# A change to a kernel

A Trainium2 kernel in raw Bass. Each change is traced through the code before it is run; then its result is given, and at the end why.

## The inputs

From the reference program:

~~~python
D_MODEL = 1024
BATCH = 1
SEQ = 512
DEPTH = 2
HEAD_DIM = 64
N_HEADS_A = D_MODEL // HEAD_DIM
WIDTH_A = N_HEADS_A * HEAD_DIM
N_Q_HEADS_B = D_MODEL // HEAD_DIM
N_KV_HEADS_B = 4
GROUP_B = N_Q_HEADS_B // N_KV_HEADS_B
WIDTH_B = N_Q_HEADS_B * HEAD_DIM
KV_WIDTH_B = N_KV_HEADS_B * HEAD_DIM
WINDOW = 128
Q_BLOCK = 128
ROT_DIM = HEAD_DIM // 4
ROPE_THETA = 500000.0
EPS = 1e-6
N_A_LAYERS = DEPTH // 2
N_B_LAYERS = DEPTH - N_A_LAYERS
DEPTH_2 = 1
D_MIX = D_MODEL
HG_HEADS = 4
HG_DK = 128
HG_DV = 128
HG_WIDTH = HG_HEADS * HG_DV
HG_CHUNK = 64
SA_HEADS = 4
SA_HEAD_DIM = 64
SA_WIDTH = SA_HEADS * SA_HEAD_DIM
IDX_HEADS = 8
IDX_DIM = 32
IDX_TOPK_MAX = 256
IDX_TOPK_DIV = 4
CV_WIDTH = D_MIX - HG_WIDTH - SA_WIDTH
CV_WIDTH_FILTER = 31
D_FF = 4 * D_MODEL
N_MOD = 6
NEG_BIG = -1e30
TINY = 1e-30
D_IN = sum(IN_SIZES)
_drawn_inputs = setup_inputs
def setup_inputs(seed=0):
    out = dict(first_inputs(seed))
    for name, value in second_inputs(seed + 1).items():
        if name != "x":
            out[name + "_2"] = value
    return out
def setup_inputs(seed=0):
    import zlib
    import numpy as np
    out = dict(_drawn_inputs(seed))
    spreads = {}
    factors = {'norm_a_g': 7.429,
     'b_forget': 4.405,
     'qnorm_a_g': 8.0,
     'knorm_a_g': 8.0,
     'kv_norm_g': 8.0,
     'knorm_b_g': 8.0,
     'norm_b_g': 8.0,
     'qnorm_b_g': 8.0,
     'sinks': 64.0,
     'norm_mix_w_2': 31.368,
     'hg_onorm_w_2': 64.0,
     'cv_b_2': 200.0,
     'cv_ln_w_2': 200.0,
     'cv_ln_b_2': 200.0,
     'ada_b_2': 7.212,
     'norm_mlp_w_2': 8.0,
     'cv_w_2': 12.502,
     'mlp_w1_2': 7.846,
     'mlp_w2_2': 7.245}
    for name, (base, spread) in spreads.items():
        noise = np.random.default_rng([zlib.crc32(name.encode()), seed]).standard_normal(out[name].shape)
        drawn = base * np.exp(spread * noise) if base else spread * noise
        out[name] = __import__('jax').numpy.asarray(drawn.astype(out[name].dtype))
    for name, factor in factors.items():
        out[name] = (out[name] * factor).astype(out[name].dtype)
    return out
~~~

## The kernel

This version passes the check below. Parts that the changes do not touch are left out, as marked.

~~~python
import math
import numpy as np
import concourse.bass as bass
from concourse import mybir
from contextlib import ExitStack
D = 1024
SEQ = 512
P = 128
KT = D // P
NQ = SEQ // P
DH = 64
WIDTH_A = 1024
# ... lines 13 to 16 left out
NEG = -1e30
HUGE = 3e38
# ... lines 19 to 22 left out
VEC = {}
# ... lines 24 to 65 left out
def wait(eng, sem, value):
    if not isinstance(value, int) or value > 0:
        eng.wait_ge(sem, value)
# ... lines 69 to 73 left out
AFTER.update({"h_gT": ("a_sq0", 8), "h_a0": ("a_sq1", 8), "h_early": ("a_wide", 10), "h_raw1": ("a_raw1", 8), "h_raw2": ("a_vraw", 8), "h_raw3": ("b_zraw", 8),
              "h_vturn": ("a_vturn", 8), "h_v": ("a_v", 8), "h_sum": ("b_rsum", 8), "h_products": ("b_scores", 32),
              "h_aT": ("b_exps", 64), "h_x": ("b_pT", 32), "h_exp": ("b_share", 8),
              "h_o": ("b_o", 16), "h_k": ("b_cos", 8), "h_state": ("b_negmax", 16), "h_meansq": ("b_spread", 8),
# ... lines 78 to 81 left out
for _n, _key in enumerate(("a", "kv", "mix", "mlp", "f")):
# ... lines 83 to 86 left out
                  for x, counter in (("log", "f_ln"), ("rooted", "f_raw"), ("spread", "c_ready"))})
    AFTER.update({f"half_{_key}": ("bk_done", 2 + 2 * _by) for _ in range(1) if _n > 1})
for _n, _key in enumerate(("a", "kv", "b", "mix", "mlp", "f")):
# ... lines 90 to 96 stand in the diff
    def __init__(self, eng, sem):
        self.eng, self.sem, self.base, self.here, self.i, self.per = eng, sem, 0, 0, 0, 0
    def __call__(self, *instructions):
        for ins in instructions:
            ins.then_inc(self.sem, 1)
            self.here += 1
        self.eng.wait_ge(self.sem, self.i * self.per + (self.base + self.here))
def repeated(eng, turns, body, link=None, first=0):
    start = link.here if link else 0
    body(first)
    if turns - first > 1:
        if link:
            per = link.here - start
# ... lines 110 to 123 left out
def build(nc, a, out):
    f32, f32r, bf16, i32, u16 = (mybir.dt.float32, mybir.dt.float32r, mybir.dt.bfloat16, mybir.dt.int32,
                                 mybir.dt.uint16)
    ALU, ACT, AX = mybir.AluOpType, mybir.ActivationFunctionType, mybir.AxisListType
    ctx = ExitStack()
    with ctx:
        def sb(name, shape, dt=f32):
            return ctx.enter_context(nc.sbuf_tensor(name, shape, dt))
        sems = {}
        def sem(name):
            counter, base = AFTER.get(name, (name, 0))
            if counter not in sems:
                sems[counter] = ctx.enter_context(nc.semaphore(counter))
            return sems[counter]
# ... lines 138 to 141 left out
        xT = sb("xT", [P, KT, SEQ])
        hi1, lo1 = sb("hi1", [P, KT, SEQ], f32r), sb("lo1", [P, KT, SEQ], f32r)
        hi2, lo2 = sb("hi2", [P, KT, SEQ], f32r), sb("lo2", [P, KT, SEQ], f32r)
# ... lines 145 to 152 stand in the diff
        turnm = sb("turnm", [P, P])
        epsc = sb("epsc", [P, 1])
        vecT = sb("vecT", [P, N_VEC])
        sq = sb("sq", [P, 2, SEQ])
        rms = sb("rms", [P, 2, SEQ])
        stat = sb("stat", [P, 2, 8, 4])
        modT = sb("modT", [P, 48])
        gainm = sb("gainm", [P, 16])
        modsum = sb("modsum", [P, 48])
        cth = sb("cth", [P, KT])
        cact = sb("cact", [P, KT])
        iwp = sb("iwp", [P, NQ, 8])
        best = sb("best", [P, 2, 8])
        sa = sb("sa", [P, 2, 4, 2, NQ])
        bs = sb("bs", [P, 2, 6, 2, NQ])
        bq = sb("bq", [P, 2, 4, 2, NQ])
        negsink = sb("negsink", [P, 16])
        dec = sb("dec", [P, 2, NQ])
        level = sb("level", [P, 7, 64], mybir.dt.uint8)
        early_ctx = ExitStack()
        def early(name, shape, dt=f32):
            return early_ctx.enter_context(nc.sbuf_tensor(name, shape, dt))
        adaw = early("adaw", [P, 2, KT, P])
        scr = early("scr", [P, 4096])
        cs = early("cs", [P, 2, SEQ])
        rinv = early("rinv", [P, 2, SEQ])
        tmp = early("tmp", [P, 2, SEQ])
        qraw, kraw, vraw = early("qraw", [P, SEQ]), early("kraw", [P, SEQ]), early("vraw", [P, SEQ])
        zraw, th = early("zraw", [P, SEQ]), early("th", [P, SEQ])
        qkv = early("qkv", [P, 3 * SEQ])
# ... lines 183 to 189 stand in the diff
        sumH = sb("sumH", [P, 3, 4, 2 * P], f32r)
        sb("beside_copies", [P, D])
        pieceH, pieceL = sb("pieceH", [P, PIECES, 4, P], f32r), sb("pieceL", [P, PIECES, 4, P], f32r)
# ... lines 193 to 199 stand in the diff
        tapT = vecT[:, VEC["taps"]:VEC["taps"] + 62]
        invf = vecT[:, VEC["inv_freq"]:VEC["inv_freq"] + 1]
        cosb, sinb = cs[:, 0, :], cs[:, 1, :]
        logits = scr[:, 0:1280]
        probs = scr[:, 1280:2560]
        probsT = scr[:, 2560:3840]
        qn, kn = qkv[:, 0:SEQ], qkv[:, SEQ:2 * SEQ]
        vp = qkv[:, 2 * SEQ:3 * SEQ].rearrange("p (q c) -> p q c", q=NQ)
        fz = kd[0:16, :, :]
        c_dram = nc.dram_tensor("c_dram", [16, SEQ], f32).ap()
        ca_dram = nc.dram_tensor("ca_dram", [1, D], f32).ap()
        allowed = qkv[:, 0:SEQ]
        iqT = cs
        ik4 = qraw
# ... lines 214 to 223 stand in the diff
        sel = flat[:, 0:1280]
        sqT, skT, svT = cbias, kd[:, 0:2, :], [vraw[:, :], zraw[:, :]]
        svp = vb[:, :, :, :].rearrange("p a b c -> p (a b c)").rearrange("p (q d) -> p q d", q=NQ)
        ca, cb, cth2 = [rms[:, 1, :], rinv[:, 1, :]], tmp, sq
        TAPS = 30
        cx = scr[:, 3072:4096].rearrange("p (c s) -> p c s", c=2)
# ... lines 230 to 232 left out
        zsig, hmean = [scr[:, at:at + SEQ] for at in (1920, 2432)]
        csq = cbias
        hq = qkv[:, SEQ:2 * SEQ]
        keT = scr[:, 1408:1792].rearrange("p (c k) -> p c k", c=3)
# ... lines 237 to 243 left out
        S = [ctx.enter_context(nc.psum_tensor(f"S{n}", [P, SEQ], f32)) for n in range(2)]
        T = [ctx.enter_context(nc.psum_tensor(f"T{n}", [P, SEQ], f32)) for n in range(2)]
# ... lines 246 to 258 left out
        piece_lo_v, piece_lo_g = sem("piece_lo_v"), sem("piece_lo_g")
# ... lines 260 to 296 left out
        A_ROUND = [[(3, 0, 4 * P)], [(2, 0, 3 * P)], [(1, 0, 2 * P), (0, 2 * P, P)]]
        A_BLOCKS = [[(3, 0), (3, 1), (3, 2), (3, 3)], [(2, 0), (2, 1), (2, 2)], [(1, 0), (1, 1), (0, 0)]]
        def unit_a(m, j):
            return Unit(UA + j if m == 0 else UA - 1 + 4 * m + j)
# ... lines 301 to 306 stand in the diff
        def unit_z(n):
            return Unit(UB + (2 * n + 2 if n < 7 else 15))
        def raised(t):
            return kd[:, 2 - 2 * (t % 2), :], kd[:, 3 - 2 * (t % 2), :]
# ... lines 311 to 314 left out
        def power(m):
            return S[0][:, :] if m == 1 else S[1][:, POWER_AT[m]:POWER_AT[m] + SEQ // m]
        def half_of(p):
            bank = T[1][:, p * 256:p * 256 + 256] if p < 2 else [S[0], T[1]][p % 2][:, 0:256]
# ... lines 319 to 326 left out
        def _(sp):
# ... lines 328 to 346 left out
            sp.dma_start(posi[:, :], a["positions"].rearrange("(a s) -> a s", a=1).partition_broadcast(P)
                         ).then_inc(sem("pos_here"), 16)
            repeated(sp, 6, pair_a, first=1)
            def load_cactb(dst):
                sp.dma_start(dst, ca_dram.partition_broadcast(P)).then_inc(sem("cactb_here"), 16)
            sp.wait_ge(sem("ca_stored"), 16)
# ... lines 353 to 383 left out
            at = 2
# ... lines 385 to 420 left out
            def pair_split(q):
                sp.wait_ge(*mark("piece_sum", 3 * q + 3))
                sp.wait_ge(*mark("piece_lo_g", 4 * q + 4))
            def load_pair(q):
                for n in range(2):
                    here = w_here[n] if q % 2 else sem(f"pair_here{n}")
                    sp.dma_start(pair_home(q)[:, n], a["weights"][UL + 34 + 2 * (q - 4) + n].rearrange("p (k n) -> p k n", k=KT)
                                 ).then_inc(here, 16)
# ... lines 429 to 481 left out
        def _(pool):
# ... lines 483 to 488 left out
                                ALU.subtract).then_inc(w_lo, 1)
            def split_next(u):
                if u.n + AHEAD < NU:
# ... lines 492 to 497 stand in the diff
            for n in range(4):
                split_next(Unit(UKV, n))
# ... lines 500 to 554 left out
            def low_of(q, i, home):
                pool.wait_ge(*mark("piece_hi", 7 * q + i + 1))
                g.tensor_tensor(pieceL[:, piece(q, i)], home, pieceH[:, piece(q, i)].bitcast(f32), ALU.subtract).then_inc(piece_lo_g, 1)
            def third_sum(q):
                raw = pair_home(q)
                pair_raw(pool, q)
                wait(pool, *mark("piece_lo_g", 4 * q - 1))
# ... lines 562 to 605 left out
        mm = nc.tensor.matmul
        FIRST, SECOND = range(KT // 2), range(KT // 2, KT)
        v, s = nc.vector, nc.scalar
        def rsqrt_scalar(link, which, scale, taken, done, mean=None):
            mean = rms[:, which, :] if mean is None else mean
            link(s.activation(rinv[:, which, :], N[:, :], ACT.Ln, bias=epsc[:, 0:1], scale=scale))
            s.activation(mean, N[:, :], ACT.Identity, bias=epsc[:, 0:1], scale=scale).then_inc(taken, 1)
            link(s.activation(rinv[:, which, :], rinv[:, which, :], ACT.Exp, scale=-0.5))
            s.activation(sq[:, which, :], rinv[:, which, :], ACT.Square).then_inc(done, 1)
        def rsqrt_vector(link, which, mean=None, root=None):
# ... lines 616 to 624 left out
        def square(act, key, k, x_ready, before=0):
# ... lines 626 to 628 left out
            s.activation((T if key == "mlp" else S)[k % 2][:, :] if k < KT - 1 else sq[:, 1, :], xT[:, k, :], ACT.Square).then_inc(sem(f"sq_{key}"), 1)
        n_log, n_mean, n_half, n_root = [stat[:, 0, 4 + n, :] for n in range(4)]
        def norm_scalar(act, key):
            act.wait_ge(sem(f"total_{key}"), 1 + since(f"total_{key}"))
            s.activation(n_log, N[:, 0:NQ], ACT.Ln, bias=epsc[:, 0:1], scale=1.0 / D).then_inc(sem(f"log_{key}"), 1)
            act.wait_ge(sem(f"log_{key}"), 1 + since(f"log_{key}"))
            s.activation(n_log, n_log, ACT.Exp, scale=-0.5).then_inc(sem(f"root_{key}"), 1)
# ... lines 636 to 639 left out
        def norm_high(act, key, tiles=range(KT)):
            _, _, shift, H, L = NORMS[key]
            for k in tiles:
                act.wait_ge(sem(f"h32_{key}"), k + 1 + since(f"h32_{key}"))
                bias = 0.0 if shift is None else modT[:, shift + k:shift + k + 1]
                s.activation(H[:, k, :], row_home(key, k), ACT.Identity, bias=bias).then_inc(sem(f"hhi_{key}"), 1)
# ... lines 646 to 651 left out
        def half_square(act, key, n, h, x_ready, before=0):
            act.wait_ge(x_ready, before + n + 1 + 2 * h)
            s.activation(sq[:, n - 6, HALF[h]], xT[:, n, HALF[h]], ACT.Square).then_inc(sem(f"sq_{key}"), 1)
        def half_scalar(act, key, h):
            part = n_log[:, 2 * h:2 * h + 2]
            act.wait_ge(sem(f"total_{key}"), 1 + h + since(f"total_{key}"))
            s.activation(part, N[:, 2 * h:2 * h + 2], ACT.Ln, bias=epsc[:, 0:1], scale=1.0 / D).then_inc(sem(f"log_{key}"), 1)
            act.wait_ge(sem(f"log_{key}"), 1 + h + since(f"log_{key}"))
            s.activation(part, part, ACT.Exp, scale=-0.5).then_inc(sem(f"root_{key}"), 1)
        def last_squares(act, key, x_ready, before=0):
# ... lines 662 to 665 left out
        def scaled_high(act, key, k):
            table, gain, _, H, _ = NORMS[key]
            s.activation(H[:, k, :], xT[:, k, :], ACT.Copy, scale=table[:, gain + k:gain + k + 1]).then_inc(sem(f"hhi_{key}"), 1)
# ... lines 669 to 711 left out
        def half_root(dve, link, key, h):
            half, root, x, mean = [t[:, 2 * h:2 * h + 2] for t in (n_half, n_root, n_log, n_mean)]
# ... lines 714 to 735 left out
        def half_vector(dve, link, ph, unit, gate, key, between=None):
# ... lines 737 to 767 left out
        def last_units(pe, ua, ub, H, L, frees, key):
            def half(n, h, part=range(KT)):
                u = [ua, ub][n]
                if part[0] == 0 and h == 0:
                    pe.wait_ge(w_lo, u.n + 1)
                    pe.wait_ge(*frees[n])
                home = (LATE[key][n] if h else G[u.bank])[:, HALF[h]]
                for k in part:
                    whi, wlo = wH[:, u.slot, k, :], wL[:, u.slot, k, :]
                    mm(home, whi, H[:, k, HALF[h]], start=(k == 0), stop=False)
                    mm(home, whi, L[:, k, HALF[h]], start=False, stop=False)
                    last = mm(home, wlo, H[:, k, HALF[h]], start=False, stop=(k == KT - 1))
                if part[-1] == KT - 1:
                    last.then_inc(gemm_done if h else sem(f"half_{key}"), 1)
# ... lines 782 to 872 left out
        def silu_scalar_1(act, link, ph, n, z, th):
            link(s.activation(th, z, ACT.Abs))
            link(s.activation(th, th, ACT.Exp, scale=-1.0))
            s.activation(th, th, ACT.Ln, bias=1.0).then_inc(sem(f"{ph}_softplus"), 1)
# ... lines 877 to 880 left out
        def silu_scalar_2(act, ph, n, th):
            act.wait_ge(sem(f"{ph}_logsig"), n + 1 + since(f"{ph}_logsig"))
            s.activation(th, th, ACT.Exp).then_inc(sem(f"{ph}_sigmoid"), 1)
# ... lines 884 to 924 left out
        def gated_high(act, ph, t, H):
            act.wait_ge(sem(f"{ph}_gated"), t + 1 + since(f"{ph}_gated"))
            s.activation(H[:, bass.ds(t, 1), :], og[:, :].unsqueeze(1), ACT.Copy).then_inc(sem(f"{ph}_gated_hi"), 1)
# ... lines 928 to 955 left out
        def ada_block(dve, b, fresh=None, copy=cactb):
# ... lines 957 to 961 left out
            v.tensor_tensor_reduce(out=home, in0=home, in1=copy, scale=1.0, scalar=0.0,
                                   op0=ALU.mult, op1=ALU.add, accum_out=modsum[:, b.n:b.n + 1]).then_inc(sem("ada_summed"), 1)
        def scores_a(pe, n, r):
            pe.wait_ge(sem("a_qk"), 2 * n + 2)
            wait(pe, sem("a_logits"), 8 * n + 2 * r)
# ... lines 967 to 988 stand in the diff
            slot = ring[:, turn % 2 * 1024:turn % 2 * 1024 + 1024]
            done = 8 * n + 2 * r
            for h in range(2):
                for q, at, w in A_ROUND[r]:
                    done += 1
                    act.wait_ge(sem("a_logits"), done)
                    part = slot[:, h * 512 + at:h * 512 + at + w]
                    s.activation(part, part, ACT.Exp, bias=sa[:, n % 2, LOW, h, q:q + 1], scale=-1.0,
                                 accum_out=sa[:, n % 2, ASUM, h, q:q + 1]).then_inc(sem("a_exps"), 1)
        def turn_a(pe, n, r):
            turn = 3 * n + r
            slot = ring[:, turn % 2 * 1024:turn % 2 * 1024 + 1024]
            for h in range(2):
                pe.wait_ge(sem("a_exps"), 8 * n + 2 * r + (h + 1) * len(A_ROUND[r]))
                wait(pe, sem("a_pT_out"), 2 * turn + h - 1)
# ... lines 1004 to 1009 left out
        def take_turned_a(act, n, r):
            turn = 3 * n + r
            slot = ringT[:, turn % 2 * 1024:turn % 2 * 1024 + 1024]
            w = len(A_BLOCKS[r]) * P
            for h in range(2):
                act.wait_ge(sem("a_pT"), 2 * turn + h + 1)
                wait(act, sem("a_o"), turn - 1)
                s.activation(slot[:, h * 512:h * 512 + w], T[h][:, 0:w], ACT.Copy).then_inc(sem("a_pT_out"), 1)
        def mix_a(pe, n, r):
            turn = 3 * n + r
# ... lines 1020 to 1022 left out
            pe.wait_ge(sem("a_pT_out"), 2 * turn + 2)
# ... lines 1024 to 1028 left out
        def shares_a(dve, n):
            dve.wait_ge(sem("a_exps"), 8 * n + 8)
            v.reciprocal(sa[:, n % 2, ASHARE], sa[:, n % 2, ASUM]).then_inc(sem("a_share"), 1)
# ... lines 1032 to 1054 left out
        def scores_c(pe, k):
# ... lines 1056 to 1058 left out
            for i, (q, at, w) in enumerate(A_ROUND[r]):
                for h in range(2):
                    if i == 0 and k:
                        pe.wait_ge(sem("a_logits"), 64 + C_DONE[k - 1] + (h + 1) * (C_DONE[k] - C_DONE[k - 1]) // 2)
                    lo, hi = h * DH, (h + 1) * DH
                    last = mm(S[h][:, at:at + w], sqT[lo:hi, t, q * P:(q + 1) * P], skT[lo:hi, t, 0:w], start=(i == 0),
                              stop=(i == len(A_ROUND[r]) - 1))
                    if i == len(A_ROUND[r]) - 1:
                        last.then_inc(sem("a_scores"), 1)
        def logits_c(dve, k):
            t, r = C_TURNS[k]
            for h in range(2):
                dve.wait_ge(sem("a_scores"), 48 + 2 * k + h + 1)
                dve.wait_ge(sem("a_pT"), 45 + 2 * k + h)
                for q, at, w in A_ROUND[r]:
                    v.memset(sa[:, t, AFREE, h, q:q + 1], 0.0)
                    v.tensor_tensor_reduce(out=slot_c(k)[:, h * 512 + at:h * 512 + at + w], in0=S[h][:, at:at + w],
                                           in1=sel[:, A_AT[q]:A_AT[q] + w], scale=-1.0, scalar=HUGE, op0=ALU.add, op1=ALU.min,
                                           accum_out=sa[:, t, LOW, h, q:q + 1]).then_inc(sem("a_logits"), 1)
        def exps_c(act, k):
            t, r = C_TURNS[k]
            done = 64 + C_DONE[k]
            for h in range(2):
                for q, at, w in A_ROUND[r]:
# ... lines 1083 to 1085 left out
                    s.activation(part, part, ACT.Exp, bias=sa[:, t, LOW, h, q:q + 1], scale=-1.0,
                                 accum_out=sa[:, t, ASUM, h, q:q + 1]).then_inc(sem("a_exps"), 1)
        def turn_c(pe, k):
            t, r = C_TURNS[k]
            for h in range(2):
                pe.wait_ge(sem("a_exps"), 64 + C_DONE[k] + (h + 1) * len(A_ROUND[r]))
# ... lines 1092 to 1114 left out
        def shares_c(dve, t):
            dve.wait_ge(sem("a_exps"), 64 + C_DONE[5 + t])
            v.reciprocal(sa[:, t, ASHARE], sa[:, t, ASUM]).then_inc(sem("a_share"), 1)
# ... lines 1118 to 1142 left out
        def scale_a(dve, m, j):
# ... lines 1144 to 1147 left out
            v.tensor_tensor(dst[:, :], (S[0] if (m, j) == (0, 1) else G[u.bank])[:, :], root_a, ALU.mult).then_inc(sem(done), 1)
        def take_az(act, link, n):
            act.wait_ge(sem("a_zraw"), n + 1)
# ... lines 1151 to 1194 stand in the diff
                    s.activation(st[:, SINKE, h, :], st[:, NEGM, h, :], ACT.Exp, bias=sinkb[:, 2 * n + h:2 * n + h + 1]
                                 ).then_inc(sem("b_sinke"), 1)
        def shares_b(dve, link, n):
            st = bs[:, n % 2]
            dve.wait_ge(sem("b_sinke"), 2 * n + 2)
            link(v.tensor_tensor(st[:, TOTAL, :, :], st[:, SUM, :, :], st[:, SINKE, :, :], ALU.add))
            v.reciprocal(st[:, SHARE, :, :], st[:, TOTAL, :, :]).then_inc(sem("b_share"), 1)
        B_BLOCKS = [[(0, 0), (1, 0), (1, 1)], [(2, 1), (2, 2), (3, 2), (3, 3)]]
        def turn_b(pe, n, r, h):
# ... lines 1204 to 1210 stand in the diff
            for h in range(2):
                act.wait_ge(sem("b_pT"), 4 * n + 2 * r + h + 1)
                wait(act, sem("b_o"), 2 * n + r)
                s.activation(pbT[:, h * 512:h * 512 + w], T[h][:, 0:w], ACT.Copy).then_inc(sem("b_pT_out"), 1)
        def mix_b(pe, n, r):
# ... lines 1216 to 1218 left out
            for i, (q, kt) in enumerate(B_BLOCKS[r]):
                for h in range(2):
                    last = mm(O[h * DH:(h + 1) * DH, q * P:(q + 1) * P], vb[:, n // 2, kt, :],
                              pbT[:, h * 512 + i * P:h * 512 + (i + 1) * P], start=(q != kt or q == 0), stop=(q == kt))
# ... lines 1223 to 1260 left out
        def take_q(act, m):
# ... lines 1262 to 1266 left out
            s.activation(q_high, G[u.bank][:, :], ACT.Copy, scale=gains[:, 2:3]).then_inc(sem("b_raw"), 1)
        def root_scalar_q(act, link, m):
            st = bq[:, m % 2]
            if m == 0:
                act.wait_ge(sem("b_rsum"), 1)
            else:
                act.wait_ge(sem("b_pT"), 4 * (m - 1) + 2)
# ... lines 1274 to 1276 left out
            s.activation(st[:, SQUARE], st[:, ROOT], ACT.Square).then_inc(sem("b_root"), 1)
        def root_vector_q(dve, link, m):
            st = bq[:, m % 2]
# ... lines 1280 to 1294 left out
        def sin_q(dve, m):
# ... lines 1296 to 1300 left out
            wait(dve, sem("b_scores"), 4 * m)
            v.tensor_tensor(qn[:, :], tmp2[:, 0, :], tmp2[:, 1, :], ALU.add).then_inc(sem("b_q"), 1)
# ... lines 1303 to 1320 left out
        def _(pe):
# ... lines 1322 to 1367 left out
            pe.wait_ge(sem("const_here"), 16 * 4)
            norm_spread(pe, "a")
            gemm_a(0, 1, range(3, KT))
            sum_tensor(pe, "a", 0, 0, mark("meansq_a", 1))
            gemm_a(0, 2, FIRST)
            sum_tensor(pe, "a", 0, 1, mark("a_sum0_taken", 1))
# ... lines 1374 to 1380 stand in the diff
                    gemm_a(n + 1, 0, FIRST if n else range(2, 4))
                scores_a(pe, n, 0)
                if more:
# ... lines 1384 to 1434 left out
            def spread_bk(n):
                pe.wait_ge(sem("bk_root"), 1)
                wait(pe, sem("bk_done"), n)
                for q in range(NQ):
                    for h in range(2):
                        at = 8 * n + 4 * h + q
# ... lines 1441 to 1534 left out
            def index_scores(first, last_):
                for n in range(first, last_):
                    q, lo = 1 + n // 8, 32 * (n % 4)
# ... lines 1538 to 1540 left out
                    mm(index_bank(n)[:, 0:(q + 1) * P], iqT[lo:lo + 32, n % 8 // 4, q * P:(q + 1) * P],
                       ik4[lo:lo + 32, 0:(q + 1) * P], start=True, stop=True, tile_position=(lo, 0)).then_inc(sem("i_scores"), 1)
# ... lines 1543 to 1575 left out
            def product(t, p):
# ... lines 1577 to 1587 left out
                for c in range(NQ):
# ... lines 1589 to 1591 left out
                    for b in range(2):
                        at = slice(c * P + 64 * b, c * P + 64 * b + 64)
# ... lines 1594 to 1664 left out
            def fill(t, k, part=range(KT // 2)):
                half = [4 * (k % 2) + n for n in part]
# ... lines 1667 to 1792 left out
            def product(q, i, home, moving, first, tiles=range(4)):
                at = piece(q, i)
# ... lines 1795 to 1805 left out
            def product_1(q):
                c, p = divmod(q, 4)
                pe.wait_ge(*mark("piece_lo_g", 4 * q + 1))
# ... lines 1809 to 1814 left out
            def product_5(q):
                c, p = divmod(q, 4)
                pe.wait_ge(*mark("piece_lo_v", 3 * q + 1))
# ... lines 1818 to 1821 left out
            def product_6(q, tiles=range(4)):
                c, p = divmod(q, 4)
                pe.wait_ge(*mark("piece_lo_v", 3 * q + 2))
# ... lines 1825 to 1827 left out
            def product_3(q, tiles=range(4)):
                c, p = divmod(q, 4)
                pe.wait_ge(*mark("piece_lo_v", 3 * q + 3))
# ... lines 1831 to 1833 left out
            def product_2(q):
                c, p = divmod(q, 4)
                pe.wait_ge(*mark("piece_lo_g", 4 * q + 2))
# ... lines 1837 to 1839 left out
            def product_7(q):
                c, p = divmod(q, 4)
                pe.wait_ge(*mark("piece_lo_g", 4 * q + 3))
# ... lines 1843 to 1845 left out
            def product_4(q):
                c, p = divmod(q, 4)
                pe.wait_ge(*mark("piece_lo_g", 4 * q + 4))
# ... lines 1849 to 1927 left out
            for q in (2, 3):
                last = nc.tensor.transpose(S[0][:, q * P:(q + 1) * P], n_root[:, q:q + 1].broadcast_to((P, P)), ident[:, :])
            last.then_inc(sem("end_spread"), 1)
        @block.scalar
        def _(act):
# ... lines 1933 to 1938 left out
            def split_next(u):
                if u.n + AHEAD < NU:
                    split_hi(Unit(u.n + AHEAD))
# ... lines 1942 to 1949 stand in the diff
                square(act, "a", k, sem(f"x_here{k // 2}"), x_here - k - 1)
            for k in range(KT):
                act.wait_ge(sem(f"x_here{k // 2}"), 16 if k > 1 else 32)
# ... lines 1953 to 1978 left out
            link(s.activation(fz[:, 1, :], fz[:, 0, :], ACT.Abs, bias=bfg[:, 0:1]))
            square_a(0, 0)
            link(s.activation(fz[:, 2, :], fz[:, 1, :], ACT.Exp, scale=-1.0))
            s.activation(fz[:, 3, :], fz[:, 2, :], ACT.Ln, bias=1.0).then_inc(sem("forget_ln"), 1)
# ... lines 1983 to 1986 left out
            act.dma_start(c_dram, fz[:, 3, :]).then_inc(sem("c_stored"), 16)
            silu_scalar_2(act, "c", 0, cth[:, :])
            root_scalar(act, link, "a", 0, 1)
            def load_c(n):
# ... lines 1991 to 1998 stand in the diff
            act.wait_ge(sem("c_silu"), 1)
            act.dma_start(ca_dram.rearrange("o (p k) -> p (o k)", p=P), cact[:, :]).then_inc(sem("ca_stored"), 16)
            for n in range(8):
# ... lines 2002 to 2050 left out
            def gained_bk(n):
                s.activation(tmp[:, n, :], [qraw, kraw][n][:, :], ACT.Copy, scale=gains[:, 3:4]).then_inc(sem("bk_gained"), 1)
# ... lines 2053 to 2060 left out
            s.activation(k_exp, N[:, 0:16], ACT.Ln, bias=epsc[:, 0:1], scale=1.0 / DH).then_inc(sem("bk_log"), 1)
            act.wait_ge(*mark("bk_log", 1))
            s.activation(k_exp, k_exp, ACT.Exp, scale=-0.5).then_inc(sem("bk_exp"), 1)
# ... lines 2064 to 2115 left out
            def raw(n):
# ... lines 2117 to 2123 left out
                s.activation(places[n][0], (N if n == 2 else G[u.bank])[:, :], ACT.Copy, scale=places[n][1]).then_inc(sem("i_raw"), 1)
# ... lines 2125 to 2132 left out
            def terms(first, last_):
                if first == 0:
                    act.wait_ge(sem("conv_in"), 2)
                    for k in range(2):
                        s.activation(cacc[:, k, :], cx[:, k, :], ACT.Identity, scale=tapT[:, 2 * TAPS + k:2 * TAPS + k + 1],
                                     bias=vecT[:, VEC["cv_b_2"] + k:VEC["cv_b_2"] + k + 1]).then_inc(sem("conv_term"), 1)
# ... lines 2139 to 2143 left out
            def relu_i(first, last_):
                for n in range(first, last_):
                    act.wait_ge(sem("i_scores"), n + 1)
                    bank = I_BANKS[n % 6][:, 0:(n // 8 + 2) * P]
                    s.activation(bank, bank, ACT.Relu, scale=IDX_SCALE).then_inc(sem("i_relu"), 1)
# ... lines 2149 to 2203 left out
            def factor(t):
# ... lines 2205 to 2209 left out
                s.activation(power(1), gl, ACT.Exp).then_inc(sem("h_exp"), 1)
# ... lines 2211 to 2221 left out
            def keys(t):
# ... lines 2223 to 2225 left out
                s.activation(raised(t)[1], klog, ACT.Exp, scale=-1.0).then_inc(sem("h_k"), 1)
# ... lines 2227 to 2368 left out
            def square_f(k, ready):
                if k == 1:
                    act.wait_ge(*mark("piece_lo_g", 4 * PAIRS - 1))
# ... lines 2372 to 2443 left out
            s.activation(end_root, S[0][:, HALF[1]], ACT.Copy).then_inc(sem("end_root"), 1)
        @block.vector
        def _(dve):
# ... lines 2447 to 2496 left out
            def angles(part):
                if part == 0:
                    dve.wait_ge(sem("pos_here"), 16)
# ... lines 2500 to 2505 left out
            def normed_a(m, which, src, dst):
                normed_vector(dve, link, "a", m, which, src, dst, which, mark("a_scores", 6 * m), sem("a_qk"))
# ... lines 2508 to 2514 left out
            dve.wait_ge(sem("const_here"), 16 * 4)
# ... lines 2516 to 2658 left out
            dve.wait_ge(sem("ada_summed"), ADA_OM)
            link(v.tensor_tensor(modT[:, 0:24], modsum[:, 0:24], vecT[:, 0:24], ALU.add))
            link(v.scalar_tensor_tensor(out=gainm[:, 0:8], in0=modT[:, 8:16], scalar=1.0,
# ... lines 2662 to 2668 stand in the diff
                            ALU.mult).then_inc(sem("iw_there"), 1)
            dve.wait_ge(sem("iw_there"), 1)
            v.tensor_copy(sel[:, 0:P], causal)
# ... lines 2672 to 2757 left out
            def joined(t, p):
# ... lines 2759 to 2765 left out
                v.copy_predicated(aT[:, :, :], mask.unsqueeze(1).broadcast_to((P, NQ, 64)), half_of(p)).then_inc(sem("h_aT"), 1)
# ... lines 2767 to 2915 left out
            def low_of(q, i):
                dve.wait_ge(*mark("piece_hi", 7 * q + i + 1))
                v.tensor_tensor(pieceL[:, piece(q, i)], second_bank if i == S2 else first_bank, pieceH[:, piece(q, i)].bitcast(f32),
                                ALU.subtract).then_inc(piece_lo_v, 1)
            def sum_1(q):
                raw = pair_home(q)
                pair_raw(dve, q)
                wait(dve, *mark("piece_lo_v", 3 * q))
# ... lines 2924 to 2927 left out
            def sum_4(q):
                dve.wait_ge(*mark("piece_lo_v", 3 * q + 1))
# ... lines 2930 to 3103 left out
def packed(inputs):
    f32 = np.float32
    half = lambda t: (np.ascontiguousarray(t, f32).view(np.uint32) >> 16).astype(np.uint16)
    rows = lambda t: np.asarray(t, f32).reshape(-1, P).T
    held = {"x": rows(inputs["x"][0].T.reshape(KT, P, SEQ).transpose(0, 2, 1)).reshape(P, KT, SEQ),
# ... lines 3109 to 3112 left out
    held["weights"] = weights
    held["ada"] = np.asarray(inputs["ada_w_2"][0]).T.reshape(48, P, KT, P).transpose(0, 1, 3, 2).reshape(48, P, D)
    vectors = np.zeros((P, N_VEC), f32)
# ... lines 3116 to 3119 left out
    for n, name in enumerate(["qnorm_a_g", "knorm_a_g", "qnorm_b_g", "knorm_b_g"]):
        vectors[:, VEC["gains"] + n] = np.tile(np.asarray(inputs[name]).reshape(DH), 2)
    vectors[:, VEC["sinks"]:VEC["sinks"] + 16] = np.asarray(inputs["sinks"]).reshape(1, 16)
    vectors[0:16, VEC["b_forget"]] = np.asarray(inputs["b_forget"]).reshape(16)
    for p in range(P):
        if p % DH < 16:
# ... lines 3126 to 3132 stand in the diff
        pair[h:h + DH, h:h + DH] = 1.0
        for r in range(8):
            turn[h + 8 + r, h + r] = -1.0
# ... lines 3136 to 3145 stand in the diff
    held["level"] = np.tile(np.stack(levels, 1), (2, 1, 1)).astype(np.uint8)
    return held
def kernel(**inputs):
    import numpy as np
# ... lines 3150 to 3153 left out
    for name, value in packed(inputs).items():
        value = np.ascontiguousarray(value)
# ... lines 3156 to 3161 left out
~~~

## The check

Each version is built for the chip and then run in the instruction-level simulator with its race detector on. The run must end, and the outputs must be finite and agree with the reference within bounds. A version can fail by a data race, a semaphore race, a deadlock, NaN or inf, wrong values, a read of memory that it has not written, or a refusal by the build. The simulator fills memory that was never written with NaN and refuses most reads of bytes that still belong to an earlier tile.

## Change 1, to the kernel above

~~~diff
--- before.py
+++ after.py
@@ -90,7 +90,7 @@
     _by = max(_n - 3, 0)
     AFTER.update({f"{x}_{_key}": (f"norm_{x}", 8 * (max(_n - 2 * (x == "h32"), 0) + _by)) for x in ("h32", "hhi", "lo")})
 AFTER.update({"piece_hi": ("x_here1", 16 - 28), "piece_sum": ("x_here2", 16 - 12), "piece_third": ("x_here3", 16 - 4),
-              "piece_lo_v": ("pos_here", 16 - 12), "piece_lo_g": ("later_here", 32 - 16), "pair_here0": ("ca_stored", 16),
+              "piece_lo_v": ("pos_here", 16 - 12), "piece_lo_g": ("later_here", 16 - 16), "pair_here0": ("ca_stored", 16),
               "pair_here1": ("ik_here", 64), "f_sum": ("const_here", 64 - 16), "f_sum_hi": ("kd_here", 128 - 12),
               "f_sum_lo": ("iw_there", 1 - 12), "x_part": ("angles", 1 - 28), "product_done": ("c_stored", 16 - 28)})
 class Link:
@@ -145,8 +145,7 @@
         w32 = sb("w32", [P, 2, KT, P])
         wH, wL = sb("wH", [P, SLOTS, KT, P], f32r), sb("wL", [P, SLOTS, KT, P], f32r)
         ident = sb("ident", [P, P])
-        identb = sb("identb", [P, P], bf16)
-        band = sb("band", [P, 3, P], bf16)
+        band = sb("band", [P, 2, P])
         ones = sb("ones", [P, P])
         pair1 = sb("pair1", [P, P])
         pair_r = sb("pair_r", [P, P], f32r)
@@ -183,7 +182,7 @@
         sg = early("sg", [P, SEQ])
         og = early("og", [P, SEQ])
         cbias = early("cbias", [P, 2, SEQ])
-        kd = early("kd", [P, 4, SEQ])
+        kd = early("kd", [P, 10, SEQ])
         vb = early("vb", [P, 4, NQ, DH])
         early_ctx.close()
         last_h, last_l = sb("last_h", [P, 4, 2 * P], f32r), sb("last_l", [P, 4, 2 * P], f32r)
@@ -193,7 +192,7 @@
         sumL = sb("sumL", [P, 3, 4, 2 * P], f32r)
         wp = sb("wp", [P, 2, KT, P])
         relu, later_half = sb("relu", [P, SEQ]), sb("later_half", [P, 2 * P])
-        causal = band[:, 0, :]
+        causal, band_row = band[:, 1, :], band[:, :, :].rearrange("p a k -> p (a k)")
         gains = vecT[:, VEC["gains"]:VEC["gains"] + 4]
         bfg = vecT[0:16, VEC["b_forget"]:VEC["b_forget"] + 1]
         sinkb = vecT[:, VEC["sinks"]:VEC["sinks"] + 16]
@@ -214,10 +213,10 @@
         flat = adaw[:, :, :, :].rearrange("p a k n -> p (a k n)")
         adab = flat.rearrange("p (b k) -> p b k", b=2)
         cactb, cactb_a = scr[:, 3072:4096], cbias[:, :, :].rearrange("p a s -> p (a s)")
-        pb, pbT = scr[:, 1024:2048], scr[:, 2048:3072]
+        pbs, pbT = [scr[:, 1024:2048], kd[:, 5:7, :].rearrange("p a s -> p (a s)")], scr[:, 2048:3072]
         ring, ringT = scr[:, 0:2048], scr[:, 2048:4096]
         LOW, ASUM, ASHARE, AFREE = range(4)
-        TOP, NEGM, SUM, SINKE, TOTAL, SHARE = range(6)
+        LEAST, NEGM, SUM, SINKE, TOTAL, SHARE = range(6)
         MEAN, SQUARE, ROOT, MINUS = range(4)
         bk = bq[:, :, :, :, :].rearrange("p a b h q -> p (a b h q)")
         k_exp, k_mean, k_half, k_root = [bk[:, 16 * n:16 * n + 16] for n in range(4)]
@@ -301,6 +300,19 @@
         def unit_az(n):
             return Unit(UA + (4 * n + 6 if n < 7 else 31))
         AT_AT = [0, 512, 896, 1152]
+        BIAS_AT = [896, 1024, 512, 0]
+        def bias_a(n):
+            return kd[:, 5 * (n % 2):5 * (n % 2) + 5, :].rearrange("p a s -> p (a s)").rearrange("p (h c) -> p h c", h=2)
+        def mask_bias(pool, n):
+            g, bias = nc.gpsimd, bias_a(n)
+            masked = causal.unsqueeze(1).broadcast_to((P, 2, P))
+            pool.wait_ge(sem(f"c_here{n % 2}"), 16 * (n // 2 + 1))
+            g.tensor_tensor(bias[:, :, 384:512], bias[:, :, 384:512], masked, ALU.add).then_inc(sem("a_bias"), 1)
+            pool.wait_ge(sem(f"c_again{n % 2}"), 16 * (n // 2 + 1))
+            g.tensor_tensor(bias[:, :, 768:896], bias[:, :, 768:896], masked, ALU.add).then_inc(sem("a_bias"), 1)
+            g.tensor_copy(bias[:, :, 1024:1152], bias[:, :, 0:128])
+            g.tensor_tensor(bias[:, :, 1152:1280], bias[:, :, 128:256], masked, ALU.add)
+            g.tensor_tensor(bias[:, :, 896:1024], bias[:, :, 0:128], masked, ALU.add).then_inc(sem("a_bias"), 1)
         B_ROUND = [[(0, 0, P), (1, P, 2 * P)], [(2, 0, 2 * P), (3, 2 * P, 2 * P)]]
         def unit_q(m):
             return Unit(UB + max(2 * m - 1, 0))
@@ -492,6 +504,9 @@
                     split_lo(Unit(u.n + AHEAD))
             pool.wait_ge(w_lo, AHEAD)
             split_next(Unit(0))
+            pool.wait_ge(sem("const_here"), 16 * 4)
+            for n in range(8):
+                mask_bias(pool, n)
             pool.wait_ge(w_lo, UA + AHEAD + 32)
             for n in range(8):
                 split_next(Unit(UOA, n))
@@ -967,22 +982,21 @@
             for i, (q, at, w) in enumerate(A_ROUND[r]):
                 for h in range(2):
                     lo, hi = h * DH, (h + 1) * DH
-                    mm(S[h][:, at:at + w], qn[lo:hi, q * P:(q + 1) * P], kn[lo:hi, 0:w], start=(i == 0), stop=False)
-            for h in range(2):
-                for i, (q, at, w) in enumerate(A_ROUND[r]):
-                    last = mm(S[h][:, at + w - P:at + w], identb[:, :], causal, start=False, stop=(i == len(A_ROUND[r]) - 1))
-                last.then_inc(sem("a_scores"), 1)
+                    last = mm(S[h][:, at:at + w], qn[lo:hi, q * P:(q + 1) * P], kn[lo:hi, 0:w], start=(i == 0),
+                              stop=(i == len(A_ROUND[r]) - 1))
+                    if i == len(A_ROUND[r]) - 1:
+                        last.then_inc(sem("a_scores"), 1)
         def logits_a(dve, n, r):
             turn = 3 * n + r
             slot = ring[:, turn % 2 * 1024:turn % 2 * 1024 + 1024]
-            dve.wait_ge(sem(f"c_here{n % 2}"), 16 * (n // 2 + 1))
+            dve.wait_ge(sem("a_bias"), 3 * n + r + 1)
             for h in range(2):
                 dve.wait_ge(sem("a_scores"), 2 * turn + h + 1)
                 wait(dve, sem("a_pT"), 2 * turn - 3 + h)
                 for q, at, w in A_ROUND[r]:
                     v.memset(sa[:, n % 2, AFREE, h, q:q + 1], 0.0)
                     v.tensor_tensor_reduce(out=slot[:, h * 512 + at:h * 512 + at + w], in0=S[h][:, at:at + w],
-                                           in1=kd[:, n % 2 * 2 + h, 0:w], scale=-1.0, scalar=HUGE, op0=ALU.add, op1=ALU.min,
+                                           in1=bias_a(n)[:, h, BIAS_AT[q]:BIAS_AT[q] + w], scale=-1.0, scalar=HUGE, op0=ALU.add, op1=ALU.min,
                                            accum_out=sa[:, n % 2, LOW, h, q:q + 1]).then_inc(sem("a_logits"), 1)
         def exps_a(act, n, r):
             turn = 3 * n + r
@@ -1151,44 +1165,37 @@
             silu_scalar_1(act, link, "a", n, zraw[:, :], th[:, :])
         def scores_b(pe, n, r):
             pe.wait_ge(sem("b_q"), n + 1)
-            wait(pe, sem("b_exps"), 8 * n + 4 * r)
-            for h in range(2):
-                if r == 0:
-                    mm(S[h][:, 0:3 * P], identb[:, :], band[:, :, :].rearrange("p a k -> p (a k)"), start=True, stop=False)
-                else:
-                    mm(S[h][:, :].rearrange("p (q k) -> p q k", q=2), identb[:, :],
-                       band[:, 1:3, :].rearrange("p a k -> p (a k)").unsqueeze(1).broadcast_to((P, 2, 2 * P)),
-                       start=True, stop=False)
+            wait(pe, sem("b_negmax"), 2 * n + r)
             for q, at, w in B_ROUND[r]:
                 for h in range(2):
                     lo, hi, k0 = h * DH, (h + 1) * DH, max(q - 1, 0) * P
                     last = mm(S[h][:, at:at + w], qn[lo:hi, q * P:(q + 1) * P], kd[lo:hi, n // 2, k0:k0 + w],
-                              start=False, stop=q % 2 == 1)
+                              start=q % 2 == 0, stop=q % 2 == 1)
                     if q % 2:
                         last.then_inc(sem("b_scores"), 1)
         def maxima_b(dve, link, n, r):
-            st = bs[:, n % 2]
+            st, turn = bs[:, n % 2], 2 * n + r
             for h in range(2):
-                dve.wait_ge(sem("b_scores"), 4 * n + 2 * r + h + 1)
-                if r == 0:
-                    v.reduce_max(st[:, TOP, h, 0:1], S[h][:, 0:P], AX.X)
-                    last = v.reduce_max(st[:, TOP, h, 1:2], S[h][:, P:3 * P], AX.X)
-                else:
-                    last = v.reduce_max(st[:, TOP, h, 2:4], S[h][:, :].rearrange("p (q k) -> p q k", q=2), AX.X)
+                dve.wait_ge(sem("b_scores"), 2 * turn + h + 1)
+                wait(dve, sem("b_pT"), 2 * turn - 3 + h)
+                for q, at, w in B_ROUND[r]:
+                    v.memset(sa[:, n % 2, AFREE, h, q:q + 1], 0.0)
+                    last = v.tensor_tensor_reduce(out=pbs[r][:, h * 512 + at:h * 512 + at + w], in0=S[h][:, at:at + w],
+                                                  in1=band_row[:, 2 * P - w:2 * P], scale=-1.0, scalar=HUGE, op0=ALU.add,
+                                                  op1=ALU.min, accum_out=st[:, LEAST, h, q:q + 1])
             qs = slice(2 * r, 2 * r + 2)
             link(last)
-            link(v.tensor_tensor(st[:, TOP, :, qs], st[:, TOP, :, qs], bq[:, n % 2, MINUS, :, qs], ALU.mult))
-            v.tensor_tensor(st[:, NEGM, :, qs], st[:, TOP, :, qs],
+            link(v.tensor_tensor(st[:, LEAST, :, qs], st[:, LEAST, :, qs], bq[:, n % 2, ROOT, :, qs], ALU.mult))
+            v.tensor_tensor(st[:, NEGM, :, qs], st[:, LEAST, :, qs],
                             negsink[:, 2 * n:2 * n + 2].unsqueeze(2).broadcast_to((P, 2, 2)), ALU.min
                             ).then_inc(sem("b_negmax"), 1)
         def exps_b(act, n, r):
             st = bs[:, n % 2]
             act.wait_ge(sem("b_negmax"), 2 * n + r + 1)
             for h in range(2):
-                wait(act, sem("b_pT"), 4 * n + 2 * r + h - 1)
                 for q, at, w in B_ROUND[r]:
-                    s.activation(pb[:, h * 512 + at:h * 512 + at + w], S[h][:, at:at + w], ACT.Exp,
-                                 bias=st[:, NEGM, h, q:q + 1], scale=bq[:, n % 2, ROOT, h, q:q + 1],
+                    part = pbs[r][:, h * 512 + at:h * 512 + at + w]
+                    s.activation(part, part, ACT.Exp, bias=st[:, NEGM, h, q:q + 1], scale=bq[:, n % 2, MINUS, h, q:q + 1],
                                  accum_out=st[:, SUM, h, q:q + 1]).then_inc(sem("b_exps"), 1)
             if r == 1:
                 for h in range(2):
@@ -1204,7 +1211,7 @@
             pe.wait_ge(sem("b_exps"), 8 * n + 4 * r + 2 * h + 2)
             wait(pe, sem("b_pT_out"), 4 * n + 2 * r + h - 1)
             for i in range(len(B_BLOCKS[r])):
-                last = nc.tensor.transpose(T[h][:, i * P:(i + 1) * P], pb[:, h * 512 + i * P:h * 512 + (i + 1) * P], ident[:, :])
+                last = nc.tensor.transpose(T[h][:, i * P:(i + 1) * P], pbs[r][:, h * 512 + i * P:h * 512 + (i + 1) * P], ident[:, :])
             last.then_inc(sem("b_pT"), 1)
         def take_turned_b(act, n, r):
             w = len(B_BLOCKS[r]) * P
@@ -1374,7 +1381,6 @@
             gemm_a(0, 2, SECOND)
             gemm_a(1, 0, range(2))
             turn_v(0)
-            pe.wait_ge(sem("later_here"), 32)
             for n in range(8):
                 more = n < 7
                 if more:
@@ -1942,8 +1948,7 @@
             act.dma_start(vecT[:, :], a["vectors"]).then_inc(sem("x_here0"), 16)
             for dst, name in ((ident, "ident"), (pair1, "pair1"), (turnm, "turnm")):
                 act.dma_start(dst[:, :], a[name]).then_inc(sem("const_here"), 16)
-            act.dma_start(band[:, :, :].bitcast(u16), a["band"]).then_inc(sem("const_here"), 16)
-            act.dma_start(identb[:, :].bitcast(u16), a["identb"]).then_inc(sem("later_here"), 16)
+            act.dma_start(band[:, :, :], a["band"]).then_inc(sem("const_here"), 16)
             act.dma_start(level[:, :, :], a["level"]).then_inc(sem("later_here"), 16)
             def square_x(k):
                 x_here = 16 if k > 1 else 32
@@ -1991,8 +1996,9 @@
                 wait(act, sem("a_logits"), (n - 1) * 8)
                 if n == 0:
                     act.wait_ge(sem("c_stored"), 16)
-                act.dma_start(kd[:, n % 2 * 2:n % 2 * 2 + 2, :], c_dram[2 * n:2 * n + 2, :].partition_broadcast(P)
-                              ).then_inc(sem(f"c_here{n % 2}"), 16)
+                for at, here in ((0, "c_here"), (SEQ, "c_again")):
+                    act.dma_start(bias_a(n)[:, :, at:at + SEQ], c_dram[2 * n:2 * n + 2, :].partition_broadcast(P)
+                                  ).then_inc(sem(f"{here}{n % 2}"), 16)
             load_c(0)
             split_a(2)
             load_c(1)
@@ -2662,7 +2668,7 @@
                                         in1=vecT[:, VEC["norm_mix_w_2"]:VEC["norm_mix_w_2"] + 8], op0=ALU.add, op1=ALU.mult))
             v.memset(stat[:, 0, 0, 0:1], 0.0).then_inc(sem("mod"), 1)
             half_vector(dve, link, "b", lambda n: Unit(UOB, n), None, "mix")
-            dve.wait_ge(sem("later_here"), 32)
+            dve.wait_ge(sem("later_here"), 16)
             link(v.memset(allowed[:, 0:3 * P], 0.0), v.tensor_copy(allowed[:, 3 * P:SEQ], causal))
             dve.wait_ge(sem("iw_turned"), 1)
             v.tensor_scalar(iwp[:, :, :], T[0][:, :].rearrange("p (q c) -> p q c", q=NQ)[:, :, 32:40], 8 ** -0.5, None,
@@ -3126,7 +3132,6 @@
             vectors[p, VEC["inv_freq"]] = ROPE[p % 8]
     held["vectors"] = vectors
     held["ident"] = np.eye(P, dtype=f32)
-    held["identb"] = half(np.eye(P))
     pair = np.zeros((P, P), f32)
     turn = np.zeros((P, P), f32)
     for h in (0, DH):
@@ -3136,10 +3141,10 @@
             turn[h + r, h + 8 + r] = 1.0
     held["pair1"], held["turnm"] = pair, turn
     at = np.arange(P)
-    band = np.zeros((P, 3, P), f32)
-    band[:, 0, :] = band[:, 2, :] = np.where(at[None, :] <= at[:, None], 0.0, NEG)
-    band[:, 1, :] = np.where(at[None, :] > at[:, None], 0.0, NEG)
-    held["band"] = half(band)
+    band = np.zeros((P, 2, P), f32)
+    band[:, 0, :] = np.where(at[None, :] > at[:, None], 0.0, NEG)
+    band[:, 1, :] = np.where(at[None, :] <= at[:, None], 0.0, NEG)
+    held["band"] = band
     at = np.arange(64)
     apart = np.where(at[None, :] > at[:, None], at[None, :] ^ at[:, None], 0)
     levels = [(apart >= 32 >> n) & (apart < 64 >> n) for n in range(6)] + [at[None, :] == at[:, None]]
~~~

### Trace

1. The diff, hunk by hunk.
 - `piece_lo_g` base 32-16 becomes 16-16 on counter `later_here`.
 - `identb` goes; `band` becomes f32 `[P, 2, P]`.
 - `kd` grows from 4 to 10 rows.
 - `causal` is `band[:, 1, :]`; `band_row` is new.
 - `pb` becomes `pbs`: scr 1024:2048 and kd rows 5:7. `TOP` is renamed `LEAST`.
 - `BIAS_AT`, `bias_a` and `mask_bias` are new, with semaphores `a_bias`, `c_again0/1`.
 - Pool runs `mask_bias` eight times.
 - `scores_a`/`logits_a` lose the PE mask matmuls.
 - `scores_b`/`maxima_b`/`exps_b`/`turn_b` write masked negatives to SBUF.
 - PE loses its `later_here` wait.
 - ACT loses one DMA, and `load_c` issues two.
 - DVE waits `later_here` 16.
 - Host packing follows.

2. Constants. `later_here` now gets one DMA, `level`, so 16. `piece_lo_g` first counts at q = 4, where 4q = 16, so base 0 and `mark("piece_lo_g", 17)` asks 17, above 16. Pool's `4 * q - 1` asks 15, already met by the DMA, just as 31 was under 32. `const_here` still gets three DMAs plus `band`, 64, so `16 * 4` and `f_sum` hold. PE's dropped wait guarded `identb`, which its printed lines no longer read.

3. Does the f32 band shift addresses? The old pair took 256 + 768 = 1024 bytes per partition; the new band takes 2*128*4 = 1024. Everything before `kd` stays put.

4. Bias layout. Rows 5*(n%2)..+5 hold 2560 = 2*1280 floats. The DMA writes c at 0:512 and 512:1024 per head. q=3 reads 0:512, with 384:512 masked. q=2 reads 512:896, with 768:896 masked. q=1 reads 1024:1280: a copy of c[0:128], then c[128:256] plus mask. q=0 reads 896:1024, c[0:128] plus mask. Each width matches `A_ROUND`, and every byte is written first.

5. Pool order inside `mask_bias`. The third increment sits on the last op, while the copy before it carries none. Could a reader see the copy unfinished? Each Q7 core works its own 16 partitions; the Trainium skill page on GPSIMD says a core starts N+1 as soon as it finishes its share of N, and completion needs all eight with writes landed. Thus the last op's completion follows each core's earlier shares. No Pool op reads what another Pool op wrote: the copy and adds read 0:256, while earlier adds wrote 384:512 and 768:896. The write to 896:1024 replaces DMA bytes only after the `c_again` wait. The operands are SBUF, legal for Pool.

6. Counts. `a_bias` wait `3 * n + r + 1`: (0,0) asks 1, (4,1) asks 14, (7,2) asks 24 = 3*8. `load_c(n)` waits `a_logits` 8(n-1): n=2 waits 8, the end of head pair 0, which used the same rows; n=7 waits 48. Those logits follow Pool's waits for the earlier c, so the next `c_here0`/`c_again0` increment is ordered after the earlier wait. First load: rows 0:5 lie over `fz`, but `c_stored` 16 follows the DMA that read `fz[:, 3, :]`.

7. Could Pool block? It does the loop between `split_next(Unit(0))` and its wait `w_lo >= UA + AHEAD + 32`, a stretch where it formerly did nothing but wait. The eight turns need `const_here`, c loads and, through those, logits, and of this Pool loop the logits need only earlier bias. No cycle shows.

8. `scores_a`. Per bank the first matmul starts and, in r=2, the second covers disjoint columns 256:384 without start, overwriting cleared bits. h=0 then h=1 increment, two per turn, matching `2 * turn + h + 1`. Values: -(S + c + mask), minimum into LOW, exp(-part + LOW). Same result as before.

9. `scores_b`. `start=q % 2 == 0` clears bits and the odd q fills the next columns: 0:128 then 128:384; 0:256 then 256:512. The wait `b_negmax` 2n+r means every earlier turn's DVE reads of S are finished; ACT no longer reads S here. `band_row[:, 2 * P - w:]` gives causal for w=128 and strict-upper then causal for 256, the old order.

10. `pbs` reuse. Turn t writes half h after `b_pT` 2t-3+h, which is the transpose of turn t-2, half h: t=2 gives 1 and 2, t=15 gives 27 and 28. ACT's in-place Exp follows `b_negmax`. At t=0, scr 1024:2048 was A's odd ring slot, last transposed in A turn 23, while DVE's last `a_pT` wait in `logits_a` asks only 44 of 48. Is that open? DVE first waits `b_scores` 1 from PE, and TensorE matmuls complete in program order, so A transposes issued before that point are done. The PE line placing `scores_b(0, 0)` is left out; printed A and B structure gives no reason to place it ahead. At t=1, rows 5:7 were bias 7, last read by DVE in `logits_a`, reads that its `a_exps` 64 wait in `shares_a` covers, with Pool finished behind `a_bias` 24.

11. Deadlock in B. The old `exps_b` waited `b_pT` through the previous turn, and the old scores waited for those exps, so PE already issued turn t-2's transposes before scores of t. The new DVE wait asks no more than that.

12. Values in B. LEAST = min of -(S+mask), times ROOT, is minus the scaled maximum; `negsink` min follows. exp(MINUS*part + NEGM), with MINUS standing where the old code used it for the negated root, equals the old exponent. DVE reads ROOT and ACT reads MINUS after `b_negmax`. Rewrites for m+2 follow ACT's `root_scalar_q`, which waits `b_pT` of m+1, later than both reads.

13. Key rows. B writes kd rows 0:4, now only bias 6 (rows 0:5) instead of 6 and 7, so old ordering after A is sufficient if it covered both; those lines are left out.

14. Early overlay. `kd` adds 12288 bytes, so `vb` moves and the early end becomes 86016 bytes past `adaw`. Late tensors (`sumL`, `wp`) lie over it at offsets depending on `PIECES`, left out. Their prefetch times and the space total cannot be formed. The semaphore count, up by three, likewise.

15. Weighing: all printed counts, layouts and signs close. The riskiest new access is DVE's first write to `pbs[0]` over A's ring, closed by the `b_scores` wait with TensorE order. The moved `vb` under late tensors remains a residual risk of a data race. The forecast is that it passes.

Verdict before the run: it passes the check (chance of passing: 73 in 100).

### Result

The version passed the check. It also gave the right result on a Trainium2 chip.

## Why change 1 passed

A near version deadlocked:

~~~text
DeadlockException: Deadlock detected!
simulate(): machine quiescent with 66 timeline(s) still parked — deadlock:
  core 0 I-11749: parked on SemWait { wait: SyncWait { sync_type: semaphore, id: 159, ant_name: Some("a_scores"), wait_mode: sem_ge_imm, wait_value: Some(1), wait_reg: None }, receive_overhead_ns: 7 }
  core 0 I-1510: parked on SemWait { wait: SyncWait { sync_type: semaphore, id: 109, ant_name: Some("later_here"), wait_mode: sem_ge_imm, wait_value: Some(32), wait_reg: None }, receive_overhead_ns: 29 }
[cut]
~~~

From that version to this one:

~~~diff
--- before.py
+++ after.py
@@ -91,5 +91,5 @@
     AFTER.update({f"{x}_{_key}": (f"norm_{x}", 8 * (max(_n - 2 * (x == "h32"), 0) + _by)) for x in ("h32", "hhi", "lo")})
 AFTER.update({"piece_hi": ("x_here1", 16 - 28), "piece_sum": ("x_here2", 16 - 12), "piece_third": ("x_here3", 16 - 4),
-              "piece_lo_v": ("pos_here", 16 - 12), "piece_lo_g": ("later_here", 32 - 16), "pair_here0": ("ca_stored", 16),
+              "piece_lo_v": ("pos_here", 16 - 12), "piece_lo_g": ("later_here", 16 - 16), "pair_here0": ("ca_stored", 16),
               "pair_here1": ("ik_here", 64), "f_sum": ("const_here", 64 - 16), "f_sum_hi": ("kd_here", 128 - 12),
               "f_sum_lo": ("iw_there", 1 - 12), "x_part": ("angles", 1 - 28), "product_done": ("c_stored", 16 - 28)})
@@ -1382,5 +1382,4 @@
             gemm_a(1, 0, range(2))
             turn_v(0)
-            pe.wait_ge(sem("later_here"), 32)
             for n in range(8):
                 more = n < 7
~~~

The change leaves `later_here` with one DMA: `identb`'s load is gone, and only `level` still does `.then_inc(sem("later_here"), 16)`. The place most easily missed was a wait elsewhere that still counted two loads.

The near version kept `pe.wait_ge(sem("later_here"), 32)` ahead of the head loop. The counter stops at 16, so that wait never ends. Its message shows it: I-1510 is parked on `later_here` at 32, and I-11749 is parked on `a_scores` at 1, which in the printed lines the PE first raises in `scores_a`, behind that wait. The message names no engines; that I-1510 is the PE's wait is likely, from the lines that differ.

The passing version deletes that wait. The PE can spare it, since it guarded `identb` and the printed PE lines no longer read `identb`; `level` is awaited by DVE with `dve.wait_ge(sem("later_here"), 16)`.

The same counter is reused for `piece_lo_g`, whose base moves from `32 - 16` to `16 - 16`. With 32 kept, later marks would ask 16 too much; that alone was not run.

The deciding rule is in the code and the message: a `wait_ge` value must be reachable from the increments that remain. Before the change two DMAs of 16 made 32 reachable.

The trace in hindsight. Step 2 decided it: `later_here` gets 16, `piece_lo_g` asks 17 at q = 4, and PE's dropped wait guarded only `identb`. The numbers recount: `a_bias` 24, `c_here` reloads after `a_logits` 8 to 48, `pbs` waits 1 and 2 at turn 2 and 27 and 28 at turn 15, 86016 bytes. Steps 10, 13 and 14 rested partly on left-out lines: where PE issues `scores_b`, what orders B's key rows after A, and the space and semaphore totals. The pass settles in the simulator that these build and run without a reported race, and the chip run gave the right result. Step 2's "no longer read" covers printed lines only; the pass agrees.

To carry over. When a change removes a DMA that raises a shared semaphore, recount every wait on that counter, on every engine and under every reused name with a base, against the increments that remain.
